# A change to a kernel

A Trainium2 kernel in raw Bass. Each change is traced through the code before it is run; then its result is given, and at the end why.

## The inputs

From the reference program:

~~~python
D_MODEL = 1024
BATCH = 1
SEQ = 256
DEPTH = 2
HEAD_DIM = 64
MIX_WIDTH = D_MODEL
FOX_HEADS = MIX_WIDTH // (4 * HEAD_DIM)
MOBA_HEADS = MIX_WIDTH // (4 * HEAD_DIM)
RWKV_HEADS = MIX_WIDTH // (2 * HEAD_DIM)
FOX_WIDTH = FOX_HEADS * HEAD_DIM
MOBA_WIDTH = MOBA_HEADS * HEAD_DIM
RWKV_WIDTH = RWKV_HEADS * HEAD_DIM
RWKV_DECAY_LORA = 64
RWKV_ICLR_LORA = 64
RWKV_GATE_LORA = 160
RWKV_GN_EPS = 64e-5
FOX_IN = 3 * FOX_WIDTH + FOX_HEADS
MOBA_IN = 3 * MOBA_WIDTH
RWKV_IN = 3 * RWKV_WIDTH + RWKV_DECAY_LORA + RWKV_ICLR_LORA + RWKV_GATE_LORA
IN_WIDTH = FOX_IN + MOBA_IN + RWKV_IN
FOX_QBLOCK = 128
MOBA_BLOCK = 256
MOBA_TOPK = 3
MOBA_QCHUNK = 32
ROPE_THETA = 500000.0
ROPE_DIM = HEAD_DIM // 4
FFN_DIM = 2816
MEM_LEN = 256
XATTN_HEADS = 4
XATTN_HEAD_DIM = 128
XATTN_WIDTH = XATTN_HEADS * XATTN_HEAD_DIM
NORM_EPS = 1e-6
CONV_WIDTH = 512
CONV_KSIZE = 3
ATTN_HEADS = 8
ATTN_WIDTH = ATTN_HEADS * HEAD_DIM
IDX_HEADS = 8
IDX_DIM = 64
INDEX_TOPK = 256
Q_BLOCK = 128
def setup_inputs(seed=0):
    out = dict(first_inputs(seed))
    for name, value in second_inputs(seed + 1).items():
        if name != "x":
            out[name + "_2"] = value
    return out
def setup_inputs(seed=0):
    import zlib
    import numpy as np
    out = dict(_drawn_inputs(seed))
    spreads = {}
    factors = {'ffn1_norm': 2.978,
     'fox_q_gain': 8.0,
     'fox_k_gain': 8.0,
     'moba_q_gain': 8.0,
     'moba_k_gain': 8.0,
     'rwkv_k_k': 4.614,
     'rwkv_ln_w': 4.202,
     'rwkv_ln_b': 3.519,
     'xattn_norm': 8.0,
     'xattn_mem_norm': 8.0,
     'xattn_q_gain': 8.0,
     'xattn_k_gain': 8.0,
     'ffn2_norm': 3.615,
     'q_norm_g_2': 29.268,
     'k_norm_g_2': 32.713,
     'norm_g_2': 2.811,
     'pool_scale_2': 8.0}
    for name, (base, spread) in spreads.items():
        noise = np.random.default_rng([zlib.crc32(name.encode()), seed]).standard_normal(out[name].shape)
        drawn = base * np.exp(spread * noise) if base else spread * noise
        out[name] = __import__('jax').numpy.asarray(drawn.astype(out[name].dtype))
    for name, factor in factors.items():
        out[name] = (out[name] * factor).astype(out[name].dtype)
    return out
~~~

## The kernel

This version passes the check below. Parts that the changes do not touch are left out, as marked.

~~~python
import numpy as np
import concourse.bass as bass
from concourse import mybir
F32 = mybir.dt.float32
F32R = mybir.dt.float32r
BF16 = mybir.dt.bfloat16
I32 = mybir.dt.int32
ACT = mybir.ActivationFunctionType
ALU = mybir.AluOpType
AX = mybir.AxisListType.X
P = 128
S = 256
NT = S // P
# ... lines 14 to 18 left out
ZR = 1824
HD = 64
# ... lines 21 to 28 left out
STREAM = UNITS + RING
assert UNITS1 % RING == 0 and UNITS2 % RING == 0
EPS = 1e-6
GN_EPS = 64e-5
NEG = -1e30
TAKEN = -3e38
ZQ, ZK, ZV, ZF, ZN = ZR, ZR + 512, ZR + 1024, ZR + 1536, ZR + 1540
PC = {n: 512 * i for i, n in enumerate(["q", "k", "v", "iq", "ik"])}
PC["iw"] = PC["ik"] + 64
# ... lines 38 to 44 stand in the diff
R_FB = ZR + 512 * 9
R_N = R_FB + 4
PW_NORM, PW_CONV, PW_N = 0, 8, 20
Q_GQ, Q_GK, Q_PS, Q_N = 0, 512, 1024, 1536
def constants():
    s = np.arange(P)[:, None]
    t = np.arange(P)[None, :]
    same = (s // 64) == (t // 64)
    c = {}
    c["ident"] = (s == t)
# ... lines 55 to 67 stand in the diff
    for g, w in enumerate((2, 4, 8, 16)):
        for q in range(S):
            lo = max(0, q - w + 1)
            band[g, lo:q + 1, q] = 1.0 / min(q + 1, w)
        band[g] -= np.eye(S)
    c["band"] = band.reshape(4, NT, P, S).transpose(2, 0, 1, 3).reshape(P, -1)
    inv = (500000.0 ** (-np.arange(0, 16, 2) / 16.0)).astype(np.float32)
    c["inv"] = np.repeat(inv[None, :], P, 0)
    inv2 = np.float32(1.0) / (10000.0 ** (np.arange(0, 64, 2) / 64.0)).astype(np.float32)
    ang = (np.arange(S, dtype=np.float32)[:, None] * inv2[None, :]).astype(np.float32).astype(np.float64)
# ... lines 78 to 88 left out
class Token:
    def __init__(self, sem, val):
        self.sem, self.val = sem, val
class Engine:
# ... lines 93 to 95 left out
    def wait(self, *toks):
        for t in toks:
            if t is None:
                continue
            if isinstance(t, (list, tuple)):
                self.wait(*t)
            elif not isinstance(t.val, int):
                self.e.wait_ge(t.sem, t.val)
            elif self.seen.get(id(t.sem), 0) < t.val:
                self.seen[id(t.sem)] = t.val
                self.e.wait_ge(t.sem, t.val)
    def done(self, ins):
        self.n += 1
        ins.then_inc(self.sem, 1)
        return Token(self.sem, self.n)
class Program:
# ... lines 112 to 117 left out
        self.last_v = None
# ... lines 119 to 136 left out
        self.SM = sb("small", [P, 512], F32)
# ... lines 138 to 140 left out
        self.PS = nc.alloc_psum_tensor("ps", [P, 8 * 512], F32)
# ... lines 142 to 146 left out
    def V(self, method, *args, after=(), **kw):
        self.dve.wait(self.last_v, *after)
        self.last_v = self.dve.done(method(*args, **kw))
        return self.last_v
    def A(self, out, in_, func, after=(), **kw):
        self.act.wait(*after)
        return self.act.done(self.act.e.activation(out, in_, func, **kw))
    def bank(self, b, n=512, nb=1):
        return self.PS[:, b * 512:b * 512 + (n if nb == 1 else nb * 512)]
    def mem(self, *shape):
        n = int(np.prod(shape))
        v = self.arena[:, self.top:self.top + n]
        self.top += n
        assert self.top <= self.arena_n, (self.top, self.arena_n)
        if len(shape) == 1:
            return v
        names = "abcd"[:len(shape)]
        return v.rearrange(f"p ({' '.join(names)}) -> p {' '.join(names)}", **dict(zip(names, shape)))
    def c(self, name):
        o, n = COFF[name]
        return self.C[:, o:o + n]
    def event(self, name, val):
        return Token(self.ev[name], val)
    def split_next(self):
# ... lines 171 to 173 left out
        use = self.scope_use + m // RING
        self.act.e.wait_ge(self.s_load[i], use * 16 + 16)
        self.act.e.wait_ge(self.s_mm, n + 1)
        self.act.e.activation(self.whi[i][:, :, :], self.raw[i][:, :, :], ACT.Copy).then_inc(self.s_hi, 1)
        self.dve.e.wait_ge(self.s_hi, n + 1)
        self.dve.e.tensor_tensor(self.wlo[i][:, :, :], self.raw[i][:, :, :], self.whi[i][:, :, :].bitcast(F32),
                                 ALU.subtract).then_inc(self.s_lo, 1)
    def products(self, jobs, ahi, alo, after=()):
# ... lines 182 to 205 left out
    def gemm_steps(self, banks, nk, kt0=0, width=512, toks=None, after=(), first=True):
# ... lines 207 to 213 left out
    def rstd(self, out, ss, n, eps, tok):
        self.dve.wait(tok)
        t = self.dve.done(self.dve.e.tensor_scalar(out, ss, 1.0 / n, eps, ALU.mult, ALU.add))
        return self.power(out, t)
# ... lines 218 to 221 left out
    def turn(self, cols, banks, gain=None, kt0=0, ready=None):
        toks, left = [None] * kt0, {}
        for k, src in enumerate(cols):
            b = banks[k % len(banks)]
            self.pe.wait(ready[k] if isinstance(ready, list) else ready, left.get(b))
# ... lines 227 to 243 left out
    def norm_turn(self, src, gain, banks, halves, slot=0, junk=None):
        toks = self.turn([[src[:, t, k * P:(k + 1) * P] for t in range(NT)] for k in range(8)], banks, gain,
                         ready=[halves[k // 4] for k in range(8)])
        rs, ss = (self.SM[:, o:o + NT] for o in (72 + 4 * slot, 74 + 4 * slot))
# ... lines 248 to 260 left out
    def project(self, nk, toks, after=()):
# ... lines 262 to 266 left out
    def ffn_in(self, j, toks=None):
        after = [] if toks else [self.event("h_ready", 2 * j)]
# ... lines 269 to 275 left out
        for t in range(NT):
# ... lines 277 to 280 left out
            self.dve.e.scalar_tensor_tensor(self.H[:, t, :], self.bank(4 + t)[:, 256:512], self.rs[0][t],
                                            self.SG[:, t, :], ALU.mult, ALU.mult).then_inc(self.ev["h_ready"], 1)
    def ffn_turn(self, j, first=False):
# ... lines 284 to 291 left out
        for kk in range(2):
            self.act.wait(self.event("h_turned", 2 * j + (kk + 1)))
            self.act.e.activation(self.HHI[:, kk, :], self.bank(6 + kk, S), ACT.Copy).then_inc(self.ev["ht_hi"], 1)
            self.dve.wait(self.event("ht_hi", 2 * j + (kk + 1)))
            self.dve.e.tensor_tensor(self.HLO[:, kk, :], self.bank(6 + kk, S), self.HHI[:, kk, :].bitcast(F32),
                                     ALU.subtract).then_inc(self.ev["ht_lo"], 1)
    def ffn_out(self, j):
        toks = []
# ... lines 300 to 316 left out
    def ffn(self, gain, jb, halves):
        toks = self.norm_turn(self.X, gain, [6, 7, 0, 1, 2, 3], halves)
        self.ffn_in(jb, toks)
        self.pe.wait(toks)
        for b in range(4):
            self.pe.e.matmul(self.bank(b), self.zero[:, 0:P], self.zero[:, :], start=True, stop=False,
                             skip_group_check=True)
# ... lines 324 to 331 left out
        toks = self.ffn_out(jb + NJ - 1)
        return [self.add_half(h, [h, 2 + h], 0.5, toks[h]) for h in range(2)]
    def column_group(self, dst, g, col, width, banks, before, toks=(), func=None):
        tok = yield from self.gemm_steps(
            banks, 8, width=width, after=[*toks, self.event("z_act", before + 2), self.event("z_dve", before + 2)])
        cols = slice(col, col + width) if isinstance(col, int) else bass.ds(col, width)
        self.act.wait(tok)
        self.act.e.activation(dst[:, 0, cols], self.bank(banks[0], width), func or ACT.Copy,
                              scale=self.rs[0][0]).then_inc(self.ev["z_act"], 1)
        if func is None:
            self.dve.wait(tok)
            self.dve.e.tensor_scalar(dst[:, 1, cols], self.bank(banks[1], width), self.rs[0][1], None,
                                     ALU.mult).then_inc(self.ev["z_dve"], 1)
        else:
            self.act.e.activation(dst[:, 1, cols], self.bank(banks[1], width), func,
# ... lines 347 to 355 left out
            for u in range(2):
                g = i * 2 + u
                self.drain(self.column_group(dst, g, g * 512, 512, [2 * u, 2 * u + 1], g - 1))
        self.loop(count, 8, body)
        return [self.event("z_act", 2 * count + 2), self.event("z_dve", 2 * count + 2)]
    def weave(self, *threads, pace=(1.0, 1.0)):
        clocks = [[0.0, n, t] for n, t in enumerate(threads)]
        while clocks:
            now = min(clocks, key=lambda c: (c[0], c[1]))
# ... lines 365 to 371 stand in the diff
        e.wait(ready)
        x3 = x.rearrange("p (h d) -> p h d", h=nh)
        t = e.done(e.e.tensor_tensor(tmp, x, x, ALU.mult))
        e.wait(t)
        t = e.done(e.e.tensor_reduce(sm, tmp.rearrange("p (h d) -> p h d", h=nh), AX, ALU.add))
        t = self.rstd(sm, sm, hd, EPS, t)
        yield 1.5 + nh * hd / 500
        e.wait(t)
        t = e.done(e.e.tensor_tensor(x3, x3, sm.unsqueeze(2).to_broadcast([P, nh, hd]), ALU.mult))
# ... lines 381 to 384 left out
    def rope(self, x, nh, half, cos, sin, tmp, ready):
        e = self.dve
        e.wait(ready)
        x1, x2 = x[:, :, 0:half], x[:, :, half:2 * half]
        cb, sb = (a.unsqueeze(1).to_broadcast([P, nh, half]) for a in (cos, sin))
        v = tmp[:, 0:3 * nh * half].rearrange("p (a h d) -> p a h d", a=3, h=nh)
# ... lines 391 to 395 left out
        e.e.tensor_tensor(x1, x1, v[:, 0], ALU.subtract)
        return e.done(e.e.tensor_tensor(x2, v[:, 2], v[:, 1], ALU.add))
    def turn_plain(self, dst, src, n, b, ready, gain=None, free=None, on=None):
        self.pe.wait(ready, free)
        for k in range(n):
            ins = self.pe.e.transpose(self.bank(b)[:, k * P:(k + 1) * P], src[:, k * P:(k + 1) * P], self.c("ident"))
        tp = self.pe.done(ins)
        e = on or self.act
        e.wait(tp)
        v = self.bank(b, n * P).rearrange("p (k c) -> p k c", k=n)
        if e is self.act:
            return e.done(e.e.activation(dst, v, ACT.Copy, scale=gain if gain is not None else 1.0))
        if gain is not None:
            return e.done(e.e.tensor_scalar(dst, v, gain, None, ALU.mult))
        return e.done(e.e.tensor_copy(dst, v))
    def softmax_pv(self, nh, hd, SB, nk, v_of, out, PT, tok, free, banks_t, bank_o, res):
        dve, act, pe = self.dve, self.act, self.pe
        mx, sm = self.SM[:, 32:32 + nh], self.SM[:, 48:48 + nh]
# ... lines 414 to 428 left out
        left, ready = {}, {}
        for g in range(0, len(todo), per):
            b = banks_t[(g // per) % len(banks_t)]
            part = todo[g:g + per]
            pe.wait(te[part[-1][0]], left.get(b), free)
# ... lines 434 to 446 left out
        for h in range(nh):
            for k in range(nkt):
                pe.wait(ready[h, k])
# ... lines 450 to 454 left out
        tp = pe.done(ins)
        dve.wait(tp, tr)
        o3 = self.bank(bank_o, nh * hd).rearrange("p (h d) -> p h d", h=nh)
        self.last_v = dve.done(dve.e.tensor_tensor(out.rearrange("p (h d) -> p h d", h=nh), o3,
                                                   sm.unsqueeze(2).to_broadcast([P, nh, hd]), ALU.mult))
        res[:] = [self.last_v, tp]
        yield 0.8
    def load(self, name, dst, src):
        assert name not in self.loaded
        self.loaded[name] = True
        self.nc.scalar.dma_start(dst, src).then_inc(self.dma[name], 16)
        return Token(self.dma[name], self.layer_no * 16 + (self.dma_base[name] + 16))
    def attention(self, par, rows, t_z, banks):
        Z = self.Z
# ... lines 469 to 471 left out
        QT, KT, SB, PT = self.mem(2, S), self.mem(2, S), self.mem(4, S), self.mem(8 * P)
        for t_ in range(NT):
# ... lines 474 to 477 left out
        tmp = SB.rearrange("p h k -> p (h k)")
# ... lines 479 to 487 left out
        self.V(v.scalar_tensor_tensor, LF, f, 0.0, ab, ALU.min, ALU.subtract, after=[t])
# ... lines 489 to 492 left out
        for t_ in range(NT):
# ... lines 494 to 508 left out
        free = None
        for fox in (True, False):
# ... lines 511 to 525 left out
            for qt in range(NT):
                nk = P * (qt + 1)
                qs = slice(qt * P, (qt + 1) * P)
                pe.wait(tq, t_lf, free, self.last_v)
                for h in range(4):
                    hp, po = h // 2, HD * (h % 2)
                    out = self.bank((even, odd)[h % 2])[:, hp * S:hp * S + nk]
                    ins = pe.e.matmul(out, QT[po:po + HD, hp, qs], KT[po:po + HD, hp, 0:nk], start=True, stop=not fox,
                                      skip_group_check=True)
                    if fox:
                        for st in range(qt + 1):
                            cum = self.c("cum")[:, st * S:(st + 1) * S]
                            pe.e.matmul(out, cum[:, qs], LF[:, st, h:h + 1].to_broadcast([P, nk]), start=False,
                                        stop=False, skip_group_check=True)
                            ins = pe.e.matmul(out, LN[:, st, h:h + 1].to_broadcast([P, P]), cum[:, 0:nk],
                                              start=False, stop=st == qt, skip_group_check=True)
# ... lines 542 to 544 left out
                for g in range(2):
                    ps = self.bank((even, odd)[g]).rearrange("p (s k) -> p s k", s=2)
                    dst = SB[:, g::2, :]
                    mask = self.c("causal").unsqueeze(1).to_broadcast([P, 2, P])
                    t_s = self.V(v.scalar_tensor_tensor, dst[:, :, nk - P:nk], ps[:, :, nk - P:nk], scale, mask,
                                 ALU.mult, ALU.add, after=[tp, free])
                    if qt:
                        t_s = self.V(v.tensor_scalar, dst[:, :, 0:P], ps[:, :, 0:P], scale, None, ALU.mult)
                yield 1
                res = []
                yield from self.softmax_pv(4, HD, SB[:, :, 0:nk], nk,
                                           lambda h, k: Z[:, k, ZV + off + h * HD:ZV + off + (h + 1) * HD],
                                           Z[:, qt, ZQ + off:ZQ + off + 256], PT, t_s, free, [bt, odd], even, res)
                self.t_att, free = res
    def rwkv(self, par, rows, lora, t_z, banks, base):
        Z, act, pe = self.Z, self.act, self.pe
# ... lines 561 to 585 stand in the diff
        t = self.V(v.memset, ZS[0:1, :], 0.0, after=[t_z])
# ... lines 587 to 607 stand in the diff
            pe.wait(ta, t0)
            for i, w in enumerate((128, 128, 32)):
                ins = pe.e.transpose(self.bank(B0)[0:w, i * P:(i + 1) * P], L[:, i * P:i * P + w], self.c("ident"))
            tp = pe.done(ins)
            self.A(LT[:, 0:2, :], self.bank(B0, 256).rearrange("p (k c) -> p k c", k=2), ACT.Copy, after=[tp])
            ta = self.A(LT[0:32, 2, :], self.bank(B0)[0:32, 256:384], ACT.Copy)
            yield 2.5
            pe.wait(ta, lora)
            W = self.LORA
            pe.e.matmul(self.bank(B1), LT[0:64, 0, :], W[0:64, 0, :], start=True, stop=True)
            pe.e.matmul(self.bank(B2), LT[64:128, 0, :], W[64:128, 0, :], start=True, stop=True)
            pe.e.matmul(self.bank(B3), LT[:, 1, :], W[:, 1, :], start=True, stop=False)
            tp = pe.done(pe.e.matmul(self.bank(B3), LT[0:32, 2, :], W[0:32, 2, :], start=False, stop=True))
            yield 3.5
            self.V(v.tensor_tensor, T1, self.bank(B1), rows[:, R_W0:R_W0 + 512], ALU.add, after=[tp])
# ... lines 623 to 629 stand in the diff
            pe.wait(t_ld)
            tp = pe.done(pe.e.matmul(self.bank(B1), self.c("cum64"), T1, start=True, stop=True))
            for hp in range(4):
                ins = pe.e.matmul(self.bank(B2)[:, 2 * hp:2 * hp + 2], T1[:, hp * P:(hp + 1) * P], self.c("ones64"),
                                  start=True, stop=True, skip_group_check=True)
            tw = pe.done(ins)
            t_cx = self.V(v.tensor_tensor, T4, self.bank(B1), T1, ALU.subtract, after=[tp])
            self.A(T2, self.bank(B1), ACT.Exp, after=[tp, t_cx])
            self.A(T3, self.bank(B1), ACT.Exp, scale=-1.0)
# ... lines 639 to 645 stand in the diff
            t = self.power(sm, t)
# ... lines 647 to 656 stand in the diff
            self.V(v.tensor_tensor, T7, T7, T5, ALU.mult)
# ... lines 658 to 755 stand in the diff
                    pe.e.matmul(self.bank(B2)[:, cols], T3[co, cols], U[co, cols], start=True, stop=False,
# ... lines 757 to 788 stand in the diff
        K, VV = self.mem(NT, 512), self.mem(NT, 512)
        MEM = self.arena[:, self.top - 2048:self.top].rearrange("p (t d) -> p t d", t=NT)
        kt = self.KT.rearrange("p h k -> p (h k)")
        self.VV = VV
        act.wait(self.t_att)
        t_mem = self.load("d_mem", MEM, self.a["mem"].rearrange("(t p) d -> p t d", p=P))
        yield 4
        toks = self.norm_turn(MEM, pv[:, PV_MEM:PV_MEM + 8], banks, [t_mem, t_mem], slot=1, junk=kt)
        rs = self.rs[1]
        yield 6
        b = banks[:2]
        tok = yield from self.gemm_steps(b, 8, toks=toks, after=[toks])
        t_k = [self.A(K[:, t, :], self.bank(b[t]), ACT.Copy, after=[tok, self.t_rs[1]], scale=rs[t])
               for t in range(NT)][-1]
        tok = yield from self.gemm_steps(b, 8, after=[t_k])
        self.t_v = [self.A(VV[:, t, :], self.bank(b[t]), ACT.Copy, after=[tok], scale=rs[t]) for t in range(NT)][-1]
        self.t_kt = []
        tmp, sm = self.Z[:, 0, ZK:ZK + 512], self.SM[:, 116:120]
        for t_ in range(NT):
            self.last_v = t = yield from self.head_norm(K[:, t_, :], 4, P, tmp, sm, [t_k, self.last_v])
            yield 1
            self.t_kt.append(self.turn_plain(self.KT[:, :, t_ * P:(t_ + 1) * P], K[:, t_, :], 4, banks[2], t,
                                             gain=pv[:, PV_XK:PV_XK + 1], free=self.t_kt[-1:]))
    def cross_attention(self, halves):
# ... lines 813 to 817 left out
        QT, tmp = self.mem(4, S), self.mem(512)
        SB, PT, O = self.mem(4, S), self.mem(8 * P), self.mem(NT, 512)
        sm = self.SM[:, 0:4]
        toks = self.norm_turn(self.X, pv[:, PV_X:PV_X + 8], [4, 5, 6, 7], halves)
# ... lines 822 to 825 left out
        for t_ in range(NT):
            t = self.drain(self.head_norm(Q[:, t_, :], 4, P, tmp, sm, [t_q[t_], *toks, self.last_v]))
# ... lines 828 to 830 left out
        free = None
        for qt in range(NT):
            pe.wait(tq, self.t_kt, free)
            for h in range(4):
                ins = pe.e.matmul(self.bank(6 + h // 2)[:, (h % 2) * S:(h % 2 + 1) * S],
                                  QT[:, h, qt * P:(qt + 1) * P], self.KT[:, h, :], start=True, stop=True,
                                  skip_group_check=True)
# ... lines 838 to 843 left out
            free = res[1]
        toks = self.turn([[O[:, t, k * P:(k + 1) * P] for t in range(NT)] for k in range(4)], [4, 5, 6, 7],
                         ready=self.last_v)
        self.top = mark
        return self.project(4, toks, after=[self.last_v])
    def block1(self):
        a = self.a
        self.top = 0
        self.XN, self.H, self.SG = self.mem(NT, D), self.mem(NT, 256), self.mem(NT, 256)
        rows, self.LORA, pv, self.Z = self.mem(R_N), self.mem(3, 512), self.mem(48), self.mem(NT, ZN)
        self.PV = pv
        fixed = self.top
        def sources(first):
            return [[self.Z[:, t, first + k * P:first + (k + 1) * P] for t in range(NT)] for k in range(4)]
        def side(par, t_rows, toks, mark):
            widths = [512, 512, ZN - 6 * 512]
            for n, w in enumerate(widths):
                g = 4 + n
                t_z = yield from self.column_group(self.Z, g, 512 * g, w, [0, 1], g)
            yield from self.attention(t_rows, rows, t_z, [0, 1, 2])
            self.top = mark
            yield from self.memory_kv(par, [0, 1, 2])
            self.t_turned = self.turn(sources(ZQ), [2], ready=(self.t_att, self.t_kt))
            yield 3
            yield from self.gemm_steps([0, 1], 4, toks=self.t_turned, after=[self.t_v])
        def layer(l):
            par = self.load("d_par", pv[:, 0:PV_N], a["pv1"][bass.ds(l, 1)].rearrange("a p n -> p (a n)"))
            t_rows = self.load("d_rows", rows, a["rows1"][bass.ds(l, 1)].rearrange("a b n -> (a b) n").to_broadcast(
                [P, R_N]))
            lora = self.load("d_lora", self.LORA, a["lora"][bass.ds(l, 1)].rearrange("a k p n -> p (a k) n"))
            halves = self.ffn(pv[:, PV_FFN1:PV_FFN1 + 8], 0, [par, par])
            toks = self.norm_turn(self.X, pv[:, PV_MIX:PV_MIX + 8], [4, 5, 6, 7], halves)
# ... lines 876 to 882 stand in the diff
            for h in range(2):
                tok = self.gemm([2 * h, 2 * h + 1], 4, kt0=4, toks=toks, first=False)
                halves.append(self.add_half(h, [2 * h, 2 * h + 1], 1.0, tok))
            self.top = fixed
            halves = self.cross_attention(halves)
            self.ffn(pv[:, PV_FFN2:PV_FFN2 + 8], NJ, halves)
        self.layers(UNITS1, layer)
    def layers(self, per, layer):
        base = self.done_units
# ... lines 892 to 895 left out
        with self.nc.Fori(0, DEPTH, engines=self.compute) as l:
            for e in self.engines:
                e.n, e.seen = 0, {}
            self.last_v = None
# ... lines 900 to 911 left out
        self.last_v = None
    def block2(self):
# ... lines 914 to 917 left out
        self.XN = self.mem(NT, D)
        Pm, rows, PW, pv, band = self.mem(NT, PN), self.mem(Q_N), self.mem(4, P), self.mem(24), self.mem(4, NT, S)
# ... lines 920 to 928 left out
        def conv_and_pool(ready, par, t_rows, t_pw, b):
            left = None
            for g2 in range(2):
                pe.wait(ready["pu"], t_band, left)
# ... lines 933 to 941 left out
            for t in range(NT):
                pe.wait(left, t_pw)
# ... lines 944 to 970 left out
        def side(toks, par, t_rows, t_pw):
            silu = {"pg", "cg", "ag"}
            ready = {}
            extras = conv_and_pool(ready, par, t_rows, t_pw, 2)
            names = ["pu", "pg", "cb", "cc", "cx", "cg", "ag"] + ["mg"] * 6
            for n, name in enumerate(names):
                g = 5 + n
                func = ACT.Silu if name in silu else ACT.Sigmoid if name == "mg" else None
                ready[name] = yield from self.column_group(Pm, g, P2 + 512 * n, 512, [0, 1], g, func=func)
                if n:
                    yield next(extras, 0)
            t1 = self.A(self.AHI[:, 0:4, :], CV, ACT.Copy, after=[self.t_conv, *ready["mg"]])
            t1 = self.V(v.tensor_tensor, self.ALO[:, 0:4, :], CV, self.AHI[:, 0:4, :].bitcast(F32), ALU.subtract,
                        after=[t1])
            left = ready["mg"]
            for h in range(2):
                tok = yield from self.gemm_steps([0, 1], 4, toks=[t1] * 4, after=[left])
                left = self.merge(merged, col, 0, h, [0, 1], tok)
                yield 0
            toks = self.turn([[col(t, "pu")[:, k * P:(k + 1) * P] for t in range(NT)] for k in range(4)],
                             [2], kt0=4, ready=(self.t_pool, self.t_branch))
            yield 3
            for h in range(2):
                tok = yield from self.gemm_steps([0, 1], 4, kt0=4, toks=toks, after=[left])
                left = self.merge(merged, col, 2, h, [0, 1], tok)
            self.t_side = left
        def layer(l):
            par = self.load("d_par", pv[:, 0:PW_N], a["pv2"][bass.ds(l, 1)].rearrange("a p n -> p (a n)"))
            t_rows = self.load("d_rows", rows, a["rows2"][bass.ds(l, 1)].rearrange("a b n -> (a b) n").to_broadcast(
                [P, Q_N]))
            t_pw = self.load("d_lora", PW, a["poolw"][bass.ds(l, 1)].rearrange("a g p n -> p (a g) n"))
            toks = self.norm_turn(self.X, pv[:, PW_NORM:PW_NORM + 8], [4, 5, 6, 7], [par, par])
            self.column_loop(Pm, 2, toks)
# ... lines 1004 to 1010 stand in the diff
                             [4, 5, 6, 7], ready=t1)
            ready = []
            for h in range(2):
                banks = [2 * h, 2 * h + 1]
                tok = self.gemm(banks, 4, toks=toks, after=[t1])
                ready += [self.merge(merged, col, 1, h, banks, tok)] * 4
            toks = self.turn([[merged[t][:, k * P:(k + 1) * P] for t in range(NT)] for k in range(8)], [4, 5, 6, 7],
                             ready=ready)
            self.project(8, toks, after=[ready[-1]])
        self.layers(UNITS2, layer)
    def merge(self, merged, col, branch, h, banks, tok):
        v = self.dve.e
        for t in range(NT):
            g = col(t, "mg", 512, branch * D + h * 512)
            last = self.V(v.tensor_tensor, g, self.bank(banks[t]), g, ALU.mult, after=[tok])
            if branch:
                m = merged[t][:, h * 512:(h + 1) * 512]
                last = self.V(v.tensor_tensor, m, m, g, ALU.add)
# ... lines 1029 to 1032 left out
    def sparse_attention(self, Pm, col, rows, t_rows, t_p, banks):
# ... lines 1034 to 1036 left out
        xn = self.XN.rearrange("p a b -> p (a b)")
        QT, KT = (xn[:, i * 1024:(i + 1) * 1024].rearrange("p (h k) -> p h k", h=4) for i in range(2))
        IQT, IKT, SB, PT = self.mem(4, S), self.mem(S), self.mem(8, S), self.mem(16 * P)
        score, M2, SC = self.mem(S), self.mem(S), self.SM[:, 128:384]
        tmp = SB.rearrange("p a b -> p (a b)")
        IK2 = self.SM[:, 384:512]
        sm = self.SM[:, 0:16]
# ... lines 1044 to 1069 left out
        free = None
        last = t1
        def scores(A, B):
            pe.wait(tq, free, last)
            for h in range(8):
                bk, slot, po = s_banks[2 * (h // 4) + h % 2], (h // 2) % 2, HD * (h % 2)
# ... lines 1076 to 1078 left out
        for qt in range(NT):
# ... lines 1080 to 1083 left out
            act.wait(free, last)
            for n, bk in enumerate(s_banks):
                h0 = 4 * (n // 2) + n % 2
# ... lines 1087 to 1108 left out
            for n, bk in enumerate(s_banks):
                h0 = 4 * (n // 2) + n % 2
# ... lines 1111 to 1117 left out
            last, free = res
# ... lines 1119 to 1143 left out
        for _ in range(AHEAD):
# ... lines 1145 to 1161 left out
def units(w, cols=None):
# ... lines 1163 to 1168 left out
    both = np.stack([w_in[:, :FFN].reshape(D, NJ, 256), w_in[:, FFN:].reshape(D, NJ, 256)], 2)
    both = both.reshape(4, 2, P, NJ, 512).transpose(3, 0, 2, 1, 4).reshape(NJ, 4, P, 1024)
# ... lines 1171 to 1175 left out
def kernel(**inputs):
# ... lines 1177 to 1201 left out
    for l in range(DEPTH):
# ... lines 1203 to 1210 left out
        rows2.append(np.concatenate([np.tile(n["q_norm_g_2"][l], 8), np.tile(n["k_norm_g_2"][l], 8),
# ... lines 1212 to 1227 left out
~~~

## The check

Each version is built for the chip and then run in the instruction-level simulator with its race detector on. The run must end, and the outputs must be finite and agree with the reference within bounds. A version can fail by a data race, a semaphore race, a deadlock, NaN or inf, wrong values, a read of memory that it has not written, or a refusal by the build. The simulator fills memory that was never written with NaN and refuses most reads of bytes that still belong to an earlier tile. The race detector takes semaphore waits and drains, with what follows from them, as order. Queue order serves between TensorE's matmuls and transposes, except in the row-tile case below; on another engine it does not order a compute instruction's write after an earlier compute instruction's read, whatever the distance. It also counts as data races, when nothing orders them, two engines on one PSUM bank and 32-partition quadrant, reads included; two matmuls from different row tiles of one tiling mode into one bank and quadrant; and two Pool instructions in which different Q7 cores both read or both write the same 16 partitions, the cores being counted from each operand's start partition. A wait on an engine's compute instruction covers its earlier compute instructions. Most reads of SBUF or PSUM bytes last written under another tensor's name are refused, padding included.

## Change 1, to the kernel above

~~~diff
--- before.py
+++ after.py
@@ -38,7 +38,7 @@
 P2 = PC["iw"] + 8
 PC.update({n: P2 + 512 * i for i, n in enumerate(["pu", "pg", "cb", "cc", "cx", "cg", "ag", "mg"])})
 PN = PC["mg"] + 3 * D
-RWKV_WORDS = 4096 + 3 * 512 + 2048 + 2 * 512
+RWKV_WORDS = 2560 + 3 * 512 + 2048 + 2 * 512
 PV_FFN1, PV_MIX, PV_X, PV_MEM, PV_FFN2, PV_XQ, PV_XK, PV_N = 0, 8, 16, 24, 32, 40, 41, 42
 R_MU = 0
 R_W0, R_A0, R_KK, R_KA, R_RK, R_LW, R_LB, R_GQ, R_GK = (ZR + 512 * i for i in range(9))
@@ -55,13 +55,13 @@
     c["cum64"] = (s <= t) & same
     c["ones64"] = np.concatenate([(s // 64 == 0), (s // 64 == 1)], 1)
     c["cum"] = np.concatenate([(s + P * k) <= np.arange(S)[None, :] for k in range(NT)], 1)
-    up_strict, up_incl = (s < t) & same, (s <= t) & same
-    c["mask4"] = np.concatenate([up_strict, up_incl, up_strict, up_incl], 1)
+    i, j = s % 64, np.arange(64)[None, :]
+    c["ident64"] = i == j
+    c["mask4"] = np.concatenate([i < j, i <= j, i < j, i <= j], 1)
     for lv in range(6):
         b = 1 << lv
-        low = ((s // (2 * b)) == (t // (2 * b))) & ((s // b) % 2 == 1) & ((t // b) % 2 == 0)
-        c[f"low{lv}"] = low
-    c["lowT0"] = c["low0"].T
+        c[f"low{lv}"] = ((i // (2 * b)) == (j // (2 * b))) & ((i // b) % 2 == 1) & ((j // b) % 2 == 0)
+    c["lowT0"] = ((i // 2) == (j // 2)) & (i % 2 == 0) & (j % 2 == 1)
     c["bd"] = (s // 64 == t // 64)
     c["causal"] = np.where(t <= s, 0.0, NEG)
     band = np.zeros((4, S, S))
@@ -365,7 +365,6 @@
             try:
                 now[0] += next(now[2]) * pace[now[1]]
             except StopIteration:
-                print("CLK", now[:2])
                 clocks.remove(now)
     def head_norm(self, x, nh, hd, tmp, sm, ready, gain=None):
         e = self.dve
@@ -561,25 +560,24 @@
         v = self.dve.e
         B0, B1, B2, B3, B4 = banks
         side_top, self.top = self.top, base
-        shared = self.mem(4096)
+        shared = self.mem(2560)
         ZS = shared[:, 0:ZR]
         T1, T2, T4, T5, T7 = (shared[:, i * 512:(i + 1) * 512] for i in range(5))
+        L, LT = T2[:, 0:288], T4[:, 0:384].rearrange("p (k c) -> p k c", k=3)
+        MK = shared[:, 0:2048].rearrange("p (h a c) -> p h a c", h=8, a=4)
         T3, T6, T8 = (self.mem(512) for _ in range(3))
         TA = self.mem(4, 4, P)
-        MK = shared.rearrange("p (h a c) -> p h a c", h=8, a=4)
         RHS, ST = self.mem(512), self.mem(4, P)
-        mk0 = shared[:, 2560:4096]
         assert self.top == base + RWKV_WORDS
         self.top = side_top
-        L, LT = mk0[:, 0:288], mk0[:, 512:512 + 384].rearrange("p (k c) -> p k c", k=3)
-        ZS2 = self.XN.rearrange("p a b -> p (a b)")[:, 0:ZR]
         xn = self.XN.rearrange("p a b -> p (a b)")
-        TI, TIT = (xn[:, i * 1024:(i + 1) * 1024].rearrange("p (h c) -> p h c", h=8) for i in range(2))
-        hh = [self.H.rearrange("p a b -> p (a b)"), self.SG.rearrange("p a b -> p (a b)")]
-        XG = [x.rearrange("p (h c) -> p h c", h=4) for x in hh]
+        ZS2 = xn[:, 0:ZR]
+        TI, TIT = (xn[:, i * 512:(i + 1) * 512].rearrange("p (h c) -> p h c", h=8) for i in range(2))
+        G, GN = [T6, xn[:, 1024:1536]], xn[:, 1536:2048]
+        XG = [x.rearrange("p a b -> p (a b)")[:, 0:256].rearrange("p (h c) -> p h c", h=4) for x in (self.H, self.SG)]
         U, WCM = rows[:, 0:512], rows[:, 512:1536].rearrange("p (c h d) -> p c h d", c=2, h=4)
-        sm = self.SM[:, 0:8]
-        sm2, sm3, WC, MU = self.SM[:, 8:16], self.SM[:, 16:24], self.SM[:, 24:32], self.SM[:, 64:72]
+        sm, sm3, WC, MU = self.SM[:, 0:8], self.SM[:, 16:24], self.SM[:, 24:32], self.SM[:, 64:72]
+        bonus = [self.SM[:, 8:16], self.SM[:, 56:64]]
         act.wait(t_z)
         shifted = [self.load("d_shift1", ZS2[1:P, :], Z[0:P - 1, 1, 0:ZR]),
                    self.load("d_shift1_row", ZS2[0:1, :], Z[P - 1:P, 0, 0:ZR])]
@@ -587,21 +585,28 @@
         act.wait(t)
         shifted.append(self.load("d_shift0", ZS[1:P, :], Z[0:P - 1, 0, 0:ZR]))
         mu = rows[:, R_MU:R_MU + ZR]
-        for t_, z in ((1, ZS2), (0, ZS)):
-            zt = Z[:, t_, 0:ZR]
-            self.V(v.tensor_tensor, z, z, zt, ALU.subtract, after=[*shifted, par])
-            self.V(v.tensor_tensor, z, z, mu, ALU.mult)
-            self.V(v.tensor_tensor, zt, zt, z, ALU.add)
-            yield 6
+        pool = self.pool
+        pool.wait(*shifted, par, t_z)
+        t_shift = None
+        for out, a, b, op in ((ZS2, ZS2, Z[:, 1, 0:ZR], ALU.subtract), (ZS2, ZS2, mu, ALU.mult),
+                              (Z[:, 1, 0:ZR], Z[:, 1, 0:ZR], ZS2, ALU.add)):
+            pool.wait(t_shift)
+            t_shift = pool.done(pool.e.tensor_tensor(out, a, b, op))
+        zt = Z[:, 0, 0:ZR]
+        self.V(v.tensor_tensor, ZS, ZS, zt, ALU.subtract, after=[*shifted, par])
+        self.V(v.tensor_tensor, ZS, ZS, mu, ALU.mult)
+        self.V(v.tensor_tensor, zt, zt, ZS, ALU.add)
+        yield 6
         self.V(v.memset, ST, 0.0)
+        later, t_y = iter(()), None
         decay = -float(np.exp(-0.5))
         h3 = lambda x: x.rearrange("p (h d) -> p h d", h=8)
         bc = lambda s: s.unsqueeze(2).to_broadcast([P, 8, HD])
         for t_ in range(NT):
             r, k, val = (Z[:, t_, i * 512:(i + 1) * 512] for i in range(3))
             zl = Z[:, t_, 3 * 512:ZR]
-            t0 = self.last_v
-            self.A(L[:, 0:64], zl[:, 0:64], ACT.Tanh, after=[t0])
+            t0 = [self.last_v, t_shift if t_ else None]
+            self.A(L[:, 0:64], zl[:, 0:64], ACT.Tanh, after=t0)
             self.A(L[:, 64:128], zl[:, 64:128], ACT.Copy)
             ta = self.A(L[:, 128:288], zl[:, 128:288], ACT.Sigmoid)
             yield 1.5
@@ -623,7 +628,7 @@
             t = self.V(v.tensor_tensor, T5, self.bank(B2), rows[:, R_A0:R_A0 + 512], ALU.add)
             self.A(T1, T1, ACT.Sigmoid, after=[t])
             t_a = self.A(T5, T5, ACT.Sigmoid)
-            t_g = self.A(T6, self.bank(B3), ACT.Copy)
+            t_g = self.A(G[t_], self.bank(B3), ACT.Copy)
             yield 2.5
             t_ld = self.V(v.tensor_scalar, T1, T1, decay, None, ALU.mult, after=[t_a])
             yield 1
@@ -639,7 +644,7 @@
             self.A(T4, T4, ACT.Exp)
             t_e = self.A(WC, self.bank(B2, 8), ACT.Exp, after=[tw])
             yield 2
-            self.V(v.tensor_tensor, T7, k, rows[:, R_KK:R_KK + 512], ALU.mult)
+            self.V(v.tensor_tensor, T7, k, rows[:, R_KK:R_KK + 512], ALU.mult, after=t0)
             self.V(v.tensor_tensor, T8, T7, T7, ALU.mult)
             self.V(v.tensor_reduce, sm, h3(T8), AX, ALU.add)
             t = self.V(v.tensor_scalar, sm, sm, 1e-24, None, ALU.max)
@@ -647,10 +652,7 @@
             self.V(v.tensor_tensor, h3(T7), h3(T7), bc(sm), ALU.mult, after=[t])
             self.V(v.scalar_tensor_tensor, T8, T5, -1.0, rows[:, R_KA:R_KA + 512], ALU.add, ALU.mult)
             self.V(v.scalar_tensor_tensor, k, T8, 1.0, k, ALU.add, ALU.mult)
-            self.V(v.tensor_tensor, T8, r, k, ALU.mult)
-            self.V(v.tensor_tensor, T8, T8, rows[:, R_RK:R_RK + 512], ALU.mult)
-            self.V(v.tensor_reduce, sm2, h3(T8), AX, ALU.add)
-            yield 8
+            yield 6
             self.V(v.tensor_tensor, T2, r, T2, ALU.mult, after=[t_e])
             t_at = self.V(v.scalar_tensor_tensor, T4, T7, -1.0, T4, ALU.mult, ALU.mult)
             self.V(v.tensor_tensor, T8, k, T3, ALU.mult)
@@ -658,98 +660,107 @@
             t_bt = self.V(v.tensor_tensor, T3, T7, T3, ALU.mult)
             for c in range(2):
                 wc = WC.rearrange("p (h c) -> p c h", c=2)[:, c, :].unsqueeze(2).to_broadcast([P, 4, P])
-                self.V(v.tensor_tensor, WCM[:, c], wc, self.c("bd").unsqueeze(1).to_broadcast([P, 4, P]), ALU.mult)
+                pool.wait(t_e)
+                t_wcm = pool.done(pool.e.tensor_tensor(WCM[:, c], wc, self.c("bd").unsqueeze(1).to_broadcast(
+                    [P, 4, P]), ALU.mult))
             yield 4.5
-            tt = [self.turn_plain(TA[:, i], src, 4, b, t_bt, free=[t_g, t_e, t_cx])
+            tt = [self.turn_plain(TA[:, i], src, 4, b, t_bt, free=[t_g, t_e, t_cx, t_y])
                   for i, (src, b) in enumerate(((T4, B0), (T2, B4), (T3, B3), (T8, B1)))]
+            self.V(v.tensor_tensor, GN, r, k, ALU.mult, after=[t_shift])
+            self.V(v.tensor_tensor, GN, GN, rows[:, R_RK:R_RK + 512], ALU.mult)
+            t_bonus = self.V(v.tensor_reduce, bonus[t_], h3(GN), AX, ALU.add)
             yield 2.5
+            chunks = [slice(0, HD), slice(HD, P)]
             t_mk = []
-            for h in range(8):
-                hp, po = h // 2, HD * (h % 2)
-                b = banks[h % 5]
-                pe.wait(tt, t_mk[h - 5] if h >= 5 else None)
-                out = self.bank(b)
-                pe.e.matmul(out[:, 0:256], TA[po:po + HD, 2, hp, :], TA[po:po + HD, 0:2, hp, :], start=True, stop=True,
-                            skip_group_check=True)
-                ins = pe.e.matmul(out[:, 256:512], TA[po:po + HD, 3, hp, :], TA[po:po + HD, 0:2, hp, :], start=True,
-                                  stop=True, skip_group_check=True)
+            for n, h0 in enumerate((0, 1, 4, 5)):
+                po = HD * (h0 % 2)
+                pe.wait(tt)
+                for i in range(2):
+                    hp = h0 // 2 + i
+                    for co in chunks:
+                        for a in range(2):
+                            out = self.bank(banks[n])[co, i * 256 + a * P:i * 256 + (a + 1) * P]
+                            ins = pe.e.matmul(out, TA[po:po + HD, 2 + a, hp, co], TA[po:po + HD, 0:2, hp, co],
+                                              start=True, stop=True, skip_group_check=True)
                 tp = pe.done(ins)
-                t_mk.append(self.V(v.tensor_tensor, MK[:, h].rearrange("p a c -> p (a c)"), out, self.c("mask4"),
-                                   ALU.mult, after=[tp]))
-                yield 0.9
-            b4 = lambda n: self.c(n).unsqueeze(1).to_broadcast([P, 4, P])
-            p4 = lambda b: self.bank(b).rearrange("p (h c) -> p h c", h=4)
+                mask = self.c("mask4").unsqueeze(1).to_broadcast([P, 2, 256])
+                t_mk.append(self.V(v.tensor_tensor, MK[:, h0:h0 + 3:2].rearrange("p h a c -> p h (a c)"),
+                                   self.bank(banks[n]).rearrange("p (h x) -> p h x", h=2), mask, ALU.mult,
+                                   after=[tp]))
+                yield 1.8
+            b4 = lambda n: self.c(n).unsqueeze(1).to_broadcast([P, 4, HD])
+            p4 = lambda b: self.bank(b, 4 * HD).rearrange("p (h c) -> p h c", h=4)
             for g in range(2):
-                nb = (B3, B4)[g]
+                nb = (B4, B0)[g]
                 pe.wait(t_mk)
                 for i in range(4):
-                    h = 2 * i + g
-                    ins = pe.e.matmul(p4(nb)[:, i, :], TA[HD * g:HD * (g + 1), 0, i, :],
-                                      TA[HD * g:HD * (g + 1), 2, i, :], start=True, stop=True, skip_group_check=True)
+                    for co in chunks:
+                        ins = pe.e.matmul(p4(nb)[co, i, :], TA[HD * g:HD * (g + 1), 0, i, co],
+                                          TA[HD * g:HD * (g + 1), 2, i, co], start=True, stop=True,
+                                          skip_group_check=True)
                 tp = pe.done(ins)
+                self.V(v.tensor_tensor, TIT[:, g::2, :], MK[:, g::2, 0, :], b4("lowT0"), ALU.mult)
+                self.V(v.tensor_tensor, TIT[:, g::2, :], TIT[:, g::2, :], b4("ident64"), ALU.add)
                 self.V(v.tensor_tensor, TI[:, g::2, :], p4(nb), b4("low0"), ALU.mult, after=[tp])
-                self.V(v.tensor_tensor, TI[:, g::2, :], TI[:, g::2, :], b4("ident"), ALU.add)
-                self.V(v.tensor_tensor, TIT[:, g::2, :], MK[:, g::2, 0, :], b4("lowT0"), ALU.mult)
-                self.V(v.tensor_tensor, TIT[:, g::2, :], TIT[:, g::2, :], b4("ident"), ALU.add)
-                yield 2.5
+                self.V(v.tensor_tensor, TI[:, g::2, :], TI[:, g::2, :], b4("ident64"), ALU.add)
+                yield 1.5
             ready = [self.last_v, self.last_v]
-            xb, tb = (B0, B2), (B1, B3)
+            xb, tb = (B1, B3), (B2, B4)
             for lv in range(1, 6):
                 tx = []
                 for g in range(2):
                     pe.wait(ready[g])
                     for i in range(4):
-                        h = 2 * i + g
-                        ins = pe.e.matmul(p4(xb[g])[:, i, :], MK[:, h, 0, :], TI[:, h, :], start=True, stop=True,
-                                          skip_group_check=True)
+                        for co in chunks:
+                            ins = pe.e.matmul(p4(xb[g])[co, i, :], MK[co, 2 * i + g, 0, :], TI[co, 2 * i + g, :],
+                                              start=True, stop=True, skip_group_check=True)
                     tp = pe.done(ins)
                     tx.append(self.V(v.tensor_tensor, XG[g], p4(xb[g]), b4(f"low{lv}"), ALU.mult, after=[tp]))
+                    next(later, None)
                     yield 0.9
                 ready = []
                 for g in range(2):
                     pe.wait(tx[g])
                     for i in range(4):
                         h = 2 * i + g
-                        ins = pe.e.matmul(p4(xb[g])[:, i, :], XG[g][:, i, :], TIT[:, h, :], start=True, stop=True,
-                                          skip_group_check=True)
-                        if lv < 5:
-                            ins = pe.e.matmul(p4(tb[g])[:, i, :], TIT[:, h, :], XG[g][:, i, :], start=True,
+                        for co in chunks:
+                            ins = pe.e.matmul(p4(xb[g])[co, i, :], XG[g][co, i, :], TIT[co, h, :], start=True,
                                               stop=True, skip_group_check=True)
+                            if lv < 5:
+                                ins = pe.e.matmul(p4(tb[g])[co, i, :], TIT[co, h, :], XG[g][co, i, :], start=True,
+                                                  stop=True, skip_group_check=True)
                     tp = pe.done(ins)
                     t = self.V(v.tensor_tensor, TIT[:, g::2, :], TIT[:, g::2, :], p4(xb[g]), ALU.add, after=[tp])
                     if lv < 5:
                         t = self.V(v.tensor_tensor, TI[:, g::2, :], TI[:, g::2, :], p4(tb[g]), ALU.add)
                     ready.append(t)
-                    yield 1.8
+                    next(later, None)
+                    yield 1.6
             y = self.bank(B4)
-            self.V(v.memset, RHS[HD:P, :], 0.0)
-            t = self.V(v.memset, U[HD:P, :], 0.0)
-            for c in range(2):
-                co = slice(HD * c, HD * (c + 1))
-                pe.wait(self.last_v)
+            t_s = self.last_v
+            for c, co in enumerate(chunks):
+                pe.wait(t_s)
                 for hp in range(4):
                     cols = slice(hp * P, (hp + 1) * P)
                     pe.e.matmul(self.bank(B0)[co, cols], TA[:, 0, hp, co], ST[:, hp, :], start=hp == 0, stop=False,
                                 skip_group_check=True)
+                for h in range(8):
+                    hc = slice(h * HD, (h + 1) * HD)
+                    ins = pe.e.matmul(self.bank(B0)[co, hc], MK[co, h, 2, :], val[co, hc], start=False, stop=True,
+                                      skip_group_check=True)
+                t = self.A(RHS[co, :], self.bank(B0)[co, :], ACT.Copy, after=[pe.done(ins)])
+                for hp in range(4):
+                    cols = slice(hp * P, (hp + 1) * P)
                     pe.e.matmul(y[co, cols], TA[:, 1, hp, co], ST[:, hp, :], start=hp == 0, stop=False,
                                 skip_group_check=True)
-                for h in range(8):
-                    hc = slice(h * HD, (h + 1) * HD)
-                    ins = pe.e.matmul(self.bank(B0)[co, hc], MK[:, h, 2, co], val[:, hc], start=False, stop=True,
-                                      skip_group_check=True)
-                tp = pe.done(ins)
                 yield 2.5
-                t = self.A(RHS[co, :], self.bank(B0)[co, :], ACT.Copy, after=[tp, t])
-                yield 0.7
                 pe.wait(t)
                 for h in range(8):
                     hc = slice(h * HD, (h + 1) * HD)
-                    ins = pe.e.matmul(self.bank(B1)[co, hc], TIT[:, h, co], RHS[:, hc], start=True, stop=True,
+                    ins = pe.e.matmul(self.bank(B1)[co, hc], TIT[co, h, :], RHS[co, hc], start=True, stop=True,
                                       skip_group_check=True)
-                tp = pe.done(ins)
-                yield 1.2
-                t = self.A(U[co, :], self.bank(B1)[co, :], ACT.Copy, after=[tp])
-                yield 0.7
+                t = self.A(U[co, :], self.bank(B1)[co, :], ACT.Copy, after=[pe.done(ins)])
+                yield 1.6
                 pe.wait(t)
                 for hp in range(4):
                     cols = slice(hp * P, (hp + 1) * P)
@@ -757,32 +768,45 @@
                                 skip_group_check=True)
                     ins = pe.e.matmul(self.bank(B2)[:, cols], T8[co, cols], val[co, cols], start=False, stop=True,
                                       skip_group_check=True)
+                self.V(v.tensor_tensor, ST, ST, self.bank(B2).rearrange("p (h c) -> p h c", h=4), ALU.add,
+                       after=[pe.done(ins)])
+                t_s = self.V(v.tensor_tensor, ST, ST, WCM[:, c], ALU.mult, after=[t_wcm])
+                for h in range(8):
+                    hc = slice(h * HD, (h + 1) * HD)
+                    pe.e.matmul(y[co, hc], MK[co, h, 1, :], U[co, hc], start=False, stop=False,
+                                skip_group_check=True)
+                    ins = pe.e.matmul(y[co, hc], MK[co, h, 3, :], val[co, hc], start=False, stop=True,
+                                      skip_group_check=True)
                 tp = pe.done(ins)
-                yield 1.8
-                self.V(v.tensor_tensor, ST, ST, p4(B2), ALU.add, after=[tp])
-                self.V(v.tensor_tensor, ST, ST, WCM[:, c], ALU.mult)
-                yield 1.4
-            for h in range(8):
-                hc = slice(h * HD, (h + 1) * HD)
-                pe.e.matmul(y[:, hc], MK[:, h, 1, :], U[:, hc], start=False, stop=False, skip_group_check=True)
-                ins = pe.e.matmul(y[:, hc], MK[:, h, 3, :], val[:, hc], start=False, stop=True, skip_group_check=True)
-            tp = pe.done(ins)
-            y3 = h3(y)
-            yield 2
-            self.V(v.tensor_reduce, MU, y3, AX, ALU.add, after=[tp])
-            self.V(v.tensor_scalar, MU, MU, 1.0 / HD, None, ALU.mult)
-            self.V(v.tensor_tensor, h3(r), y3, bc(MU), ALU.subtract)
-            self.V(v.tensor_tensor, T2, r, r, ALU.mult)
-            self.V(v.tensor_reduce, sm3, h3(T2), AX, ALU.add)
-            t = self.rstd(sm3, sm3, HD, GN_EPS, self.last_v)
-            self.V(v.tensor_tensor, h3(r), h3(r), bc(sm3), ALU.mult, after=[t])
-            self.V(v.tensor_tensor, r, r, rows[:, R_LW:R_LW + 512], ALU.mult)
-            self.V(v.tensor_tensor, r, r, rows[:, R_LB:R_LB + 512], ALU.add)
-            yield 6
-            self.V(v.tensor_tensor, h3(T2), h3(val), bc(sm2), ALU.mult)
-            self.V(v.tensor_tensor, r, r, T2, ALU.add)
-            self.t_rwkv = self.V(v.tensor_tensor, r, r, T6, ALU.mult, after=[t_g])
-            yield 2
+                yield 3
+            t_y = self.A(r, y, ACT.Copy, after=[tp, t_bonus, t_at])
+            later = self.group_norm(r, val, rows, GN, MU, sm3, bonus[t_], G[t_], [t_y, t_g])
+        for _ in later:
+            yield 1.5
+    def group_norm(self, r, val, rows, tmp, MU, ss, bonus, gate, ready):
+        v = self.dve.e
+        h3 = lambda x: x.rearrange("p (h d) -> p h d", h=8)
+        bc = lambda s: s.unsqueeze(2).to_broadcast([P, 8, HD])
+        self.V(v.tensor_reduce, MU, h3(r), AX, ALU.add, after=ready)
+        self.V(v.tensor_scalar, MU, MU, 1.0 / HD, None, ALU.mult)
+        yield
+        self.V(v.tensor_tensor, h3(r), h3(r), bc(MU), ALU.subtract)
+        yield
+        self.V(v.tensor_tensor, tmp, r, r, ALU.mult)
+        yield
+        self.V(v.tensor_reduce, ss, h3(tmp), AX, ALU.add)
+        t = self.rstd(ss, ss, HD, GN_EPS, self.last_v)
+        self.V(v.tensor_tensor, h3(tmp), h3(val), bc(bonus), ALU.mult)
+        yield
+        self.V(v.tensor_tensor, h3(r), h3(r), bc(ss), ALU.mult, after=[t])
+        yield
+        self.V(v.tensor_tensor, r, r, rows[:, R_LW:R_LW + 512], ALU.mult)
+        yield
+        self.V(v.tensor_tensor, r, r, rows[:, R_LB:R_LB + 512], ALU.add)
+        yield
+        self.V(v.tensor_tensor, r, r, tmp, ALU.add)
+        yield
+        self.t_rwkv = self.V(v.tensor_tensor, r, r, gate, ALU.mult)
     def memory_kv(self, par, banks):
         pv, act = self.PV, self.act
         self.KT = self.mem(4, S)
@@ -876,7 +900,8 @@
             t_z = self.column_loop(self.Z, 2, [*halves, *toks])
             self.top = fixed + RWKV_WORDS
             rec = self.rwkv(t_rows, rows, lora, [*t_z, *toks], [3, 4, 5, 6, 7], fixed)
-            self.weave(rec, side(par, t_rows, toks, fixed + RWKV_WORDS))
+            self.weave(rec, side(par, t_rows, toks, fixed + RWKV_WORDS),
+                       pace=(1.0, 1.55))
             self.gemm([2, 3], 4, toks=self.t_turned, after=[self.t_kt, self.t_turned])
             toks = self.turn(sources(0), [4, 5, 6, 7], kt0=4, ready=(self.t_rwkv,))
             halves = []
@@ -1004,7 +1029,7 @@
             t_q = self.drain(self.column_group(Pm, 4, PC["ik"], 72, [0, 1], 4))
             self.top = rest
             self.weave(self.sparse_attention(Pm, col, rows, t_rows, [*t_q, *toks], [3, 4, 5, 6, 7]),
-                       side(toks, par, t_rows, t_pw))
+                       side(toks, par, t_rows, t_pw), pace=(2.1, 1.0))
             for t in range(NT):
                 t1 = self.V(v.tensor_tensor, col(t, "q"), col(t, "q"), col(t, "ag"), ALU.mult, after=[self.t_side])
             toks = self.turn([[col(t, "q")[:, k * P:(k + 1) * P] for t in range(NT)] for k in range(4)],
~~~

### Trace

**1. Hunks in order.**
- `RWKV_WORDS` drops from 8704 to 7168.
- Constants `ident64`, `mask4`, `low*`, `lowT0` become 64-column patterns.
- A print is removed.
- `shared` is 2560 words. `L` aliases `T2`, `LT` aliases `T4`, `MK` covers words 0:2048. `TI`, `TIT`, `G[1]`, `GN` take quarters of `XN`. `bonus` is `SM[8:16]` and `SM[56:64]`.
- The tile-1 token shift moves to Pool (`t_shift`).
- The gate goes to `G[t_]`, and the `T7` write waits on `t0`.
- The bonus moves after the turns, into `GN`. `WCM` is written on Pool.
- The MK, inverse and state matmuls are split per chunk `co`, with banks reassigned.
- `y` is copied to `r` on ScalarE. `group_norm` is deferred and interleaved.
- Two `pace` values change.

**2. Space.** 2560 + 3·512 + 2048 (`TA`) + 512 (`RHS`) + 512 (`ST`) = 7168, which meets the assert. `ZS` needs 1824 ≤ 2560 words. The total shrinks.

**3. Pool shift.** Operands are SBUF only and all start at partition 0, so each core keeps its own 16 partitions. The three ops are chained by `pool.wait(t_shift)`. The first waits on `*shifted, par, t_z`, which covers the DMA that reads `Z[0:P-1, 1]`. VectorE's write of `Z[:, 0]` also waits on `*shifted`. Whether `self.pool` exists and belongs to `self.compute` and `self.engines` is decided in lines left out.

**4. Does anything overwrite `mu` or `ZS2` while Pool still reads them?** `mu` is `rows[:, 0:1824]`, and `WCM` is `rows[:, 512:1536]`.
- Pool op 2 reads `mu`. Op 3 is issued after `pool.wait` on op 2, so the later `WCM` write follows op 2.
- VectorE reads `mu` in `ZS*mu`. The chain is: that op → `t0` → ScalarE Tanh → `t_e` → `pool.wait(t_e)`.
- `GN` (words 1536:2048 of `XN`) overlaps `ZS2`, and its first write carries `after=[t_shift]`.
- `TI` and `TIT` are written later on the `V` chain.
- `U` is written by ScalarE after TensorE waits on `t_s`, which follows `GN`.
- `G[1]` is written after the trip-1 Tanh waits on `t_shift`.

All of these close on printed waits.

**5. Trip-1 `WCM` write against the trip-0 reads.** Trip-1 `t0` holds `last_v`, the last `ST*WCM` multiply. ScalarE waits on it, `t_e` follows, and Pool waits on `t_e`. Both slices are covered by `t_wcm`, the second Pool token, since a wait covers earlier instructions.

**6. `L` and `LT` aliases.**
- Trip 0: `L` lies in `ZS`, whose last reader precedes `t0`.
- `T2 ← Exp` waits on `tp` of the `cum64` matmul, which covers the transposes that read `L` and the matmuls that read `LT`.
- `T4` is written with `after=[tp]` on the same token.
- Trip 1: `L` and `LT` lie in `MK`, last read by the final `y` matmuls. `t_y = self.A(r, y, ..., after=[tp, ...])` makes ScalarE wait on that `tp` before the Tanh.
- `T1` on VectorE waits on the LoRA `tp`, a later TensorE token.

**7. MK matmuls.** `banks` is [3, 4, 5, 6, 7], and n = 0..3 uses banks 3, 4, 5, 6. Within one n, `po` is fixed, so the row tile is the same. The output partitions `co` give two column tiles in different quadrants. The moving operand is 2×64 = 128 columns, matching `out`. Consecutive n use different banks.
- `pe.wait(tt)` covers the copies out of B0, B1 and B3. B2 was last read at `t_e`.
- `MK` overwrites `T1`, `T2`, `T4`, `T5`, whose transposes precede `tp`.
- `MK[:, h0:h0+3:2]` gives heads (0,2), (1,3), (4,6), (5,7), matching `hp = h0//2 + i`.

**8. `nb` and inverse levels.** `nb` is B4 for g = 0 and B0 for g = 1, with rows 0:64 and 64:128 in separate banks after `pe.wait(t_mk)`. In the levels, the operands `MK[co]` and `TI[co]` start at the same partition as the output `[co]`. Row tile 0 writes quadrants 0–1 and row tile 64 writes quadrants 2–3. One bank is shared, but never one quadrant, so the check's rule is not met. Reuse of `xb` and `tb` is ordered by `ready[g]` and `tx[g]`. At lv = 1, `ready` is `last_v`, after the read of B4.

**9. State loop, c = 0, bank B0.** The `TA[:, 0, hp, co]` matmuls have K = 128 and the `MK[co, h, 2]` matmuls have K = 64. Both write quadrants 0–1 with no wait between them. The check's rule names row tiles of one tiling mode, and these differ in mode. A 128-row with 64-row mix also stands in unchanged code: `W[:, 1]` then `W[0:32, 2]` into B3, and the `fox` scores. The Trainium skill does not say how mixed modes behave. For c = 1 the K = 64 operands start at partition 64, which is the riskiest form.

Flags: `start=hp == 0` clears the bits of that bank on the quadrants of `co`. hp 1–3 then overwrite, and the MK matmuls add. The same holds for `y`, where the c = 1 start leaves quadrants 0–1 alone. ScalarE reads only `B0[co]` after `pe.done(ins)`, while TensorE writes B4.

**10. Bank B2 across chunks.** c = 0 writes from row tile 0 and c = 1 from row tile 64, on all quadrants. Between them, VectorE waits on `pe.done(ins)` and TensorE runs `pe.wait(t_s)`, so they are ordered.
- `ST` is rewritten after that same token, which covers the `y` matmuls that read `ST`.
- The memsets of `RHS` and `U` are gone, but only `[co]` is now read, and ScalarE writes it first.
- The trip-1 `RHS` and `U` writes follow TensorE tokens later than their readers.

**11. `t_y` and the deferred norm.** `r` is overwritten after `t_bonus` and `t_at`. B4 is reused in trip 1 under `free=[..., t_y]`.
- `next(later)` runs 4 times per level, 20 in all. The generator has 9 yields and ends on call 10.
- `GN` is written for the trip-1 bonus before the levels start, then used as `tmp` on the `V` chain.
- `bonus[0]` and `bonus[1]` are separate, and `G[0]` and `G[1]` are separate.
- `SM[56:64]` clears `softmax_pv` at `SM[48:52]` for nh = 4.
- `tmp = r*r` is overwritten after the reduce, and the `V` wait on `last_v` orders it.
- `h3(r)*bc(ss)` waits on `t`.
- The final `t_rwkv` covers both tiles.
- Pool's last `WCM` token is awaited through `t_wcm` on each trip.

**12. Values.** `mask4` is 256 wide, laid out as (a, kind, 64), which matches `MK[h, 0..3]`. `lowT0` (i even, j odd, same pair) is the transpose of `low0`. The bonus is taken before `r` changes. The line `T2 = r*T2` leaves `r` intact.

**13. Pace.** The threads use banks 0–2 and 3–7, and the printed waits refer only to instructions already emitted. `SM[0:8]` use inside `attention`, and the event counts of `gemm_steps` under the new interleaving, sit in lines left out.

**14. Weighing.** No printed line gives a certain fault. The riskiest new access is the K = 64 write from partition 64 onto a K = 128 write in B0 and B4. It rests on TensorE queue order and on the rule's limit to one tiling mode. Next come the Pool accesses to `XN` and `rows`, closed by `after=[t_shift]` and `pool.wait(t_e)`. A pass is forecast, with a data race as the likeliest alternative.

Verdict before the run: it passes the check (chance of passing: 66 in 100).

### Result

The version passed the check.

## Why change 1 passed

A near version failed with a data race:

~~~text
PsumBankConflict: PSUM bank conflict (core 0): DVE READ(ps) and the earlier PE WRITE(ps) both use PSUM bank 1, partitions 0-31, and nothing orders them: the earlier instruction is PE instruction #1624 and engine DVE is only synchronized with PE instructions through #1621.
Prior Instruction I-2408 :  PE Matmult out=[dt.float32@ps_set+768:[[4096, 128], [1, 128]]] in=[dt.float32@const_tables_set+258:[[1930, 128], [1, 128]], dt.float32@arena_set+28071:[[30792, 128], [0, 128]]] start_tensor_calc=False stop_tensor_calc=True tile_size=(128, 128) tile_position=(0, 0)  update:S[done_pe]++1
[cut]
~~~

From that version to this one:

~~~diff
--- before.py
+++ after.py
@@ -599,5 +599,5 @@
         yield 6
         self.V(v.memset, ST, 0.0)
-        later = iter(())
+        later, t_y = iter(()), None
         decay = -float(np.exp(-0.5))
         h3 = lambda x: x.rearrange("p (h d) -> p h d", h=8)
@@ -665,7 +665,7 @@
                     [P, 4, P]), ALU.mult))
             yield 4.5
-            tt = [self.turn_plain(TA[:, i], src, 4, b, t_bt, free=[t_g, t_e, t_cx])
+            tt = [self.turn_plain(TA[:, i], src, 4, b, t_bt, free=[t_g, t_e, t_cx, t_y])
                   for i, (src, b) in enumerate(((T4, B0), (T2, B4), (T3, B3), (T8, B1)))]
-            self.V(v.tensor_tensor, GN, r, k, ALU.mult)
+            self.V(v.tensor_tensor, GN, r, k, ALU.mult, after=[t_shift])
             self.V(v.tensor_tensor, GN, GN, rows[:, R_RK:R_RK + 512], ALU.mult)
             t_bonus = self.V(v.tensor_reduce, bonus[t_], h3(GN), AX, ALU.add)
@@ -778,6 +778,7 @@
                     ins = pe.e.matmul(y[co, hc], MK[co, h, 3, :], val[co, hc], start=False, stop=True,
                                       skip_group_check=True)
+                tp = pe.done(ins)
                 yield 3
-            t_y = self.A(r, y, ACT.Copy, after=[pe.done(ins), t_bonus, t_at])
+            t_y = self.A(r, y, ACT.Copy, after=[tp, t_bonus, t_at])
             later = self.group_norm(r, val, rows, GN, MU, sm3, bonus[t_], G[t_], [t_y, t_g])
         for _ in later:
~~~

The weak point is the token count, a rule of the code: `done` runs `self.n += 1` when called and attaches `then_inc` to `ins`. A token's value matches the semaphore only if `done` is called in emission order. The Trainium skill, "PSUM — Partial Sum Buffer", states that matmuls complete in program order. At each `yield`, `weave` may let `side` emit matmuls.

This version calls `tp = pe.done(ins)` before `yield 3`. The near version called `pe.done(ins)` after it, for the last chunk. A `side` token taken in that gap was numbered one too low, because the earlier `y` matmul also increments `done_pe`. Its wait was met one increment early.

The message fits. Offset 768 is column 256 of bank 1, width 128, with a constant table, a broadcast operand, `stop_tensor_calc=True` and `S[done_pe]++1`. That is likely the `LN`/`cum` matmul in `attention` for h = 3, qt = 0. The reader is likely `scalar_tensor_tensor` with `after=[tp, free]`. From #1621 to #1624 is three instructions, as many as the matmuls of one head at qt = 0. What #1621 is, the message does not print.

These `attention` lines stand unchanged in the passing kernel, protected by the correct count. The same page agrees that an unordered pair on one bank and quadrant can collide. Behaviour on the chip: not run.

The trace in hindsight. Steps 4 to 11 closed the printed waits and decided the forecast. No step tested `pe.done(ins)` against `yield`; step 6 used `tp` without asking.

False steps:
- Step 7, "`T1`, `T2`, `T4`, `T5`, whose transposes": of these only `T4` and `T2` are transposed.
- Step 9, "128-row with 64-row mix" for `W[0:32, 2]`: that operand has 32 rows.
- Step 11, "9 yields and ends on call 10": 8 yields, ending on call 9.

Steps 3 and 13 rested on left-out lines, and step 9 partly on unchanged code. Step 5 took `last_v` for the last `ST*WCM` multiply, but a `V` call in `side` at `yield 3` may have moved it on; the later token covers the multiply too. The pass settles, for the simulator only, that `self.pool` works and that the mixed-mode writes into B0 and B4 are accepted. On the chip: not run.

To carry over. Where generator threads interleave on one engine and tokens come from a counter raised at call time, check after moving a wait that each `done(ins)` is called before the next `yield`. If the other thread takes a token in that gap, a late call can show up as a race in the other thread's unchanged code.
